# A change to a kernel

A Trainium2 kernel in raw Bass. Each change is traced through the code before it is run; then its result is given, and at the end why.

## The inputs

From the reference program:

~~~python
D_MODEL = 2048
BATCH = 1
SEQ = 256
DEPTH = 2
DEC_BATCH = 8
DEC_SEQ = 4
PAST_LEN = 2048
PAGE_SIZE = 128
EXPAND = 2
D_INNER = EXPAND * D_MODEL
N_AB = (DEPTH + 1) // 2
N_C = DEPTH // 2
CHUNK = 64
EPS = 1e-6
GLA_WIDTH = D_INNER // 2
GLA_HEADS = 4
GLA_DK = GLA_WIDTH // 2 // GLA_HEADS
GLA_DV = GLA_WIDTH // GLA_HEADS
GLA_QK = GLA_HEADS * GLA_DK
GLA_LOWRANK = 16
GLA_GATE_TEMP = 16.0
ML_WIDTH = D_INNER // 2
ML_HEADS = 4
ML_DK = ML_WIDTH // 2 // ML_HEADS
ML_DV = ML_WIDTH // ML_HEADS
ML_QK = ML_HEADS * ML_DK
ML_CONV = 4
AB_SPLITS = (GLA_QK, GLA_QK, GLA_WIDTH, GLA_WIDTH, GLA_LOWRANK,
             ML_QK, ML_QK, ML_WIDTH, ML_WIDTH, ML_WIDTH, ML_HEADS, ML_HEADS)
AB_IN = 2 * GLA_QK + 2 * GLA_WIDTH + GLA_LOWRANK + 2 * ML_QK + 3 * ML_WIDTH + 2 * ML_HEADS
SSD_HEAD_DIM = 64
SSD_HEADS = D_INNER // SSD_HEAD_DIM
SSD_GROUPS = 8
SSD_HPG = SSD_HEADS // SSD_GROUPS
SSD_STATE = 128
SSD_CONV = 4
SSD_CONV_DIM = D_INNER + 2 * SSD_GROUPS * SSD_STATE
~~~

The reference program's inputs, by name, type and shape:

~~~text
x_prompt: float32 [1, 256, 2048]
x_sample: float32 [8, 4, 2048]
state_gla: float32 [1, 8, 4, 256, 512]
state_mlstm_c: float32 [1, 8, 4, 256, 512]
state_mlstm_n: float32 [1, 8, 4, 256]
state_mlstm_m: float32 [1, 8, 4]
state_mlstm_conv: float32 [1, 8, 3, 2048]
state_ssm: float32 [1, 8, 64, 64, 128]
state_ssm_conv: float32 [1, 8, 3, 6144]
norm_ab: float32 [1, 2048]
w_in_ab: float32 [1, 2048, 14360]
gla_w_a2: float32 [1, 16, 1024]
gla_b_a: float32 [1, 1024]
gla_norm: float32 [1, 2048]
mlstm_conv_w: float32 [1, 4, 2048]
mlstm_conv_b: float32 [1, 2048]
mlstm_b_i: float32 [1, 4]
mlstm_b_f: float32 [1, 4]
mlstm_norm: float32 [1, 2048]
w_out_ab: float32 [1, 4096, 2048]
norm_c: float32 [1, 2048]
w_in_c: float32 [1, 2048, 10304]
ssd_conv_w: float32 [1, 4, 6144]
ssd_conv_b: float32 [1, 6144]
ssd_dt_bias: float32 [1, 64]
ssd_a_log: float32 [1, 64]
ssd_d: float32 [1, 64]
ssd_norm: float32 [1, 4096]
w_out_c: float32 [1, 4096, 2048]
final_norm: float32 [2048]
~~~

## The kernel

This version passes the check below. Parts that the changes do not touch are left out, as marked.

~~~python
from contextlib import ExitStack
import concourse.bass as bass
import numpy as np
from concourse import mybir
from concourse.alu_op_type import AluOpType as ALU
F32 = mybir.dt.float32
F32R = mybir.dt.float32r
U32 = mybir.dt.uint32
ACT = mybir.ActivationFunctionType
P = 128
D = 2048
TP, NB, TD = 256, 8, 4
TS = NB * TD
T = TP + TS
S0 = TP
KT = D // P
# ... lines 17 to 22 left out
EPS = 1e-6
# ... lines 24 to 26 left out
C_NAB, C_NC, C_FN, C_GN, C_MN, C_BA, C_MCB = 0, 16, 32, 48, 64, 80, 88
# ... lines 28 to 33 left out
        self.eng, self.sem, self.n = eng, sem, 0
    def then_wait(self, ins):
        ins.then_inc(self.sem, 1)
        self.n += 1
        self.eng.wait_ge(self.sem, self.n)
# ... lines 39 to 41 left out
class Core:
    def __init__(self, nc, ctx):
        self.nc, self.ctx = nc, ctx
        sb, ps = self.sb, self.ps
        self.xn_hi = sb("xn_hi", [P, KT, T], F32R)
        self.xn_lo = sb("xn_lo", [P, KT, T], F32R)
# ... lines 48 to 50 left out
        self.ident = sb("ident", [P, P])
        self.ones = sb("ones", [P, P])
        self.tri = sb("tri", [P, P])
        self.smask = sb("smask", [P, TS])
        self.seg = sb("seg", [P, NB])
        self.fold = sb("fold", [P, TS])
        self.keep = sb("keep", [P, T])
        self.parT = sb("parT", [P, 640])
        self.bank = [ps(f"bank{i}", [P, 512]) for i in range(8)]
    def sb(self, name, shape, dt=F32, ctx=None):
        return (ctx or self.ctx).enter_context(self.nc.sbuf_tensor(name, shape, dt))
# ... lines 62 to 66 left out
def load_unit(sp, core, ws, quad, j, src):
    sp.wait_ge(ws["split"], quad * UNITS + (j + 1))
    sp.sem_inc(ws["turns"], 1)
    sp.dma_start(core.w_raw[:, j % RAW], src).then_inc(ws["arrived"][j % RAW], 16)
def split_hi_unit(act, core, ws, quad, j):
    act.wait_ge(ws["arrived"][j % RAW], quad * (16 * UNITS // RAW) + 16 * (j // RAW + 1))
    act.wait_ge(ws["used"], quad * UNITS + (j + 1))
    act.activation(core.w_hi[:, j], core.w_raw[:, j % RAW], ACT.Copy).then_inc(ws["hi"], 1)
def split_lo_unit(dve, core, ws, quad, j):
    dve.wait_ge(ws["hi"], quad * UNITS + (j + 1))
    dve.tensor_tensor(core.w_lo[:, j], core.w_raw[:, j % RAW], core.w_hi[:, j].bitcast(F32),
                      ALU.subtract).then_inc(ws["split"], 1)
# ... lines 79 to 90 left out
def split_hi(act, core, ws, quad):
    for j in range(UNITS):
        split_hi_unit(act, core, ws, quad, j)
# ... lines 94 to 96 left out
def rsqrt_act(act, out, var, steps):
    steps.then_wait(act.activation(out, var, ACT.Ln))
    return act.activation(out, out, ACT.Exp, scale=-0.5)
def rsqrt_newton(dve, r, var, tmp, steps):
    steps.then_wait(dve.tensor_tensor(tmp, r, r, ALU.mult))
    steps.then_wait(dve.scalar_tensor_tensor(tmp, tmp, -0.5, var, ALU.mult, ALU.mult))
    return dve.scalar_tensor_tensor(r, tmp, 1.5, r, ALU.add, ALU.mult)
# ... lines 104 to 107 left out
class NormJob:
    def __init__(self, core, sem, tag, xT, wcol, sq, var, r, tmp, y=None):
        self.core, self.xT, self.wcol, self.y = core, xT, wcol, y
        self.sq, self.var, self.r, self.tmp = sq, var, r, tmp
        self.ready, self.squared, self.scaled, self.high, self.var_ok, self.r0, self.done, self.sq_free, self.total = (
            sem(f"{tag}_{n}") for n in "x_ready squared scaled high variance r_first normed sq_free total".split())
        self.root = sem(f"{tag}_root")
        self.stored = [sem(f"{tag}_x_stored{q}") for q in range(KT // 4)]
    def store(self, sp, dst, q):
        sp.wait_ge(self.ready, 4 * q + 4)
        sp.dma_start(dst[:, 4 * q:4 * q + 4], self.xT[:, 4 * q:4 * q + 4]).then_inc(self.stored[q], 16)
    def scalar_square(self, act, k, wait):
        if k >= 4:
            act.wait_ge(self.sq_free, k - 3)
        act.wait_ge(self.ready, wait)
        act.activation(self.sq[:, k % 4], self.xT[:, k], ACT.Square).then_inc(self.squared, 1)
    def vector_sum(self, dve, k, slot):
        dve.wait_ge(self.squared, k + 1)
        if isinstance(k, int) and k == 0:
            dve.tensor_copy(self.tmp[:], self.sq[:, slot]).then_inc(self.sq_free, 1)
        else:
            dve.wait_ge(self.sq_free, k)
            dve.tensor_tensor(self.tmp[:], self.tmp[:], self.sq[:, slot], ALU.add).then_inc(self.sq_free, 1)
    def tensor_columns(self, pe, bank):
        pe.wait_ge(self.sq_free, KT)
        one = self.core.ones[:, 0:2]
        pe.matmul(bank[:, 0:2], self.tmp[:, 0:P], one, start=True, stop=True)
        pe.matmul(bank[:, 2:4], self.tmp[:, P:2 * P], one, start=True, stop=True)
        pe.matmul(bank[:, 4:6], self.tmp[:, S0 - P + TS:T], one, start=True, stop=True)
        pe.matmul(bank[0:TS, 4:6], self.tmp[:, S0:T], one, start=True, stop=True).then_inc(self.total, 1)
    def vector_columns(self, dve, bank, steps):
        var, r = self.var[:, 0:6], self.r[:, 0:6]
        dve.wait_ge(self.total, 1)
        dve.tensor_scalar(var, bank[:, 0:6], 1.0 / D, EPS, ALU.mult, ALU.add).then_inc(self.var_ok, 1)
        dve.wait_ge(self.r0, 1)
        rsqrt_newton(dve, r, var, self.var[:, 16:22], steps).then_inc(self.root, 1)
    def scalar_columns(self, act, steps):
        act.wait_ge(self.var_ok, 1)
        rsqrt_act(act, self.r[:, 0:6], self.var[:, 0:6], steps).then_inc(self.r0, 1)
    def tensor_total(self, pe, bank):
        pe.wait_ge(self.sq_free, KT)
        pe.matmul(bank[:, 0:T], self.core.ones[:], self.tmp[:], start=True, stop=True).then_inc(self.total, 1)
    def scalar_r(self, act, steps, then=None):
        act.wait_ge(self.var_ok, 1)
        rsqrt_act(act, self.r[:], self.var[:], steps).then_inc(self.r0, 1)
        if then is not None:
            then()
        if self.y is None:
            for i in range(0, KT, 4):
                act.wait_ge(self.scaled, i // 4 + 1)
                act.activation(self.core.xn_hi[:, i:i + 4], self.xT[:, i:i + 4], ACT.Copy).then_inc(self.high, 1)
    def vector(self, dve, bank, steps, between=None):
        dve.wait_ge(self.total, 1)
        dve.tensor_scalar(self.var[:], bank[:, 0:T], 1.0 / D, EPS, ALU.mult, ALU.add).then_inc(self.var_ok, 1)
        if between is not None:
            between()
        dve.wait_ge(self.r0, 1)
        steps.then_wait(rsqrt_newton(dve, self.r[:], self.var[:], self.tmp[:], steps))
        c = self.core
        for k in range(KT):
            if self.y is None and k % 4 == 0:
                dve.wait_ge(self.stored[k // 4], 16)
            w = c.parT[:, self.wcol + k:self.wcol + k + 1]
            x = self.xT[:, k]
            ins = dve.scalar_tensor_tensor(x, x, w, self.r[:], ALU.mult, ALU.mult)
            if self.y is not None:
                ins.then_inc(self.done, 1)
            elif k % 4 == 3:
                ins.then_inc(self.scaled, 1)
            if self.y is None and k % 4 == 3 and k > 3:
# ... lines 178 to 187 stand in the diff
        if k % 4 == 0:
            pe.wait_ge(normed, k // 4 + 1)
        pe.matmul(out, hi[:, k], core.xn_hi[:, k], start=k == 0, stop=False)
        pe.matmul(out, hi[:, k], core.xn_lo[:, k], start=False, stop=False)
        ins = pe.matmul(out, lo[:, k], core.xn_hi[:, k], start=False, stop=k == KT - 1)
    ins.then_inc(done, 1)
def gate_weights(core, ctx):
    return [core.sb("gate_" + n, [P, KT, 96], d, ctx) for n, d in (("w", F32), ("w_hi", F32R), ("w_lo", F32R))]
def setup(nc, core, io, scr, ws, gw):
    with ExitStack() as tmp:
        sb = lambda n, s, d=F32: core.sb(n, s, d, tmp)
        sem = lambda n: nc.alloc_semaphore(name="su_" + n)
        xr = sb("x_rows", [P, 3, D])
        xT = sb("su_xT", [P, KT, T])
# ... lines 202 to 208 stand in the diff
        ppar, msteps, gw_in, gw_hi, gw_lo, prod = (sem(n) for n in "par_pe pool gate_w_in gate_w_hi gate_w_lo product".split())
        norm = NormJob(core, sem, "norm", xT, C_NAB, sq, var, r, t1)
        block = tmp.enter_context(nc.Block())
        rows = lambda ap: ap.rearrange("o (t c) -> (o t) c", c=P)
        plan = [(rows(io["norm_ab"]), 0, 0), (rows(io["norm_c"]), 0, 16),
                (io["final_norm"].rearrange("(t c) -> t c", c=P), 0, 32), (rows(io["gla_norm"]), 0, 48),
                (rows(io["mlstm_norm"]), 0, 64), (rows(io["gla_b_a"]), 0, 80), (rows(io["mlstm_conv_b"]), 0, 88),
                (io["mlstm_conv_w"].rearrange("o k (t c) -> (o k t) c", c=P), 1, 0), (rows(io["ssd_norm"]), 1, 64),
                (io["ssd_conv_w"][:, 0:2].rearrange("o k (t c) -> (o k t) c", c=P), 2, 0),
                (io["ssd_conv_w"][:, 2:4].rearrange("o k (t c) -> (o k t) c", c=P), 3, 0),
                (rows(io["ssd_conv_b"]), 4, 0)]
        @block.sync
        def _(sp):
            for q in range(4):
                c = slice(q * D // 4, (q + 1) * D // 4)
                for j in range(2):
                    sp.dma_start(xr[:, j, c], io["x_prompt"][0, j * P:(j + 1) * P, c]).then_inc(x_in[q], 16)
                sp.dma_start(xr[0:TS, 2, c], io["x_sample"].rearrange("b t c -> (b t) c")[:, c]).then_inc(x_in[q], 16)
            wq = io["w_in_ab"][0].rearrange("(k p) c -> p k c", p=P)
            for j in range(UNITS):
                sp.dma_start(core.w_raw[:, j], wq[:, UK * j:UK * j + UK, 0:GW]).then_inc(ws["arrived"][j], 16)
            for q in range(KT // 4):
                norm.store(sp, scr["x0T"], q)
        @block.gpsimd
        def _(pool):
            pool.memset(gw[0][:], 0.0).then_inc(msteps, 1)
            pool.memset(core.ident[:], 0.0)
            pool.memset(core.tri[:], 1.0)
            pool.memset(core.smask[:], 1.0)
            pool.memset(segw[:], 1.0).then_inc(msteps, 1)
            pool.wait_ge(msteps, 2)
            pool.affine_select(out=core.ident[:], in_=core.ident[:], compare_op=ALU.not_equal, fill=1.0,
                               base=0, pattern=[[-1, P]], channel_multiplier=1)
            pool.affine_select(out=core.tri[:], in_=core.tri[:], compare_op=ALU.is_ge, fill=0.0,
                               base=0, pattern=[[1, P]], channel_multiplier=-1)
            sm, sg = samples(core.smask[:]), segw[:]
            pool.affine_select(out=sm, in_=sm, compare_op=ALU.is_ge, fill=0.0, base=96,
                               pattern=[[TD, NB], [1, TD]], channel_multiplier=-1)
            pool.affine_select(out=sg, in_=sg, compare_op=ALU.is_ge, fill=0.0, base=0,
                               pattern=[[-TS, 4], [-TD, NB]], channel_multiplier=1).then_inc(msteps, 1)
            pool.wait_ge(msteps, 3)
            pool.affine_select(out=sm, in_=sm, compare_op=ALU.is_ge, fill=0.0, base=-96,
                               pattern=[[-TD, NB], [0, TD]], channel_multiplier=1)
            pool.affine_select(out=sg, in_=sg, compare_op=ALU.is_ge, fill=0.0, base=TD - 1,
                               pattern=[[TS, 4], [TD, NB]], channel_multiplier=-1).then_inc(made, 1)
            for src, slot, row in plan[6:]:
                pool.dma_start(par[row:row + src.shape[0], slot], src).then_inc(p_in_pool, 16)
            wv = io["w_in_ab"][0].rearrange("(k p) c -> p k c", p=P)
            for c, src, n in ((0, 6144, 16), (32, 14352, 4), (64, 14356, 4)):
                pool.dma_start(gw[0][:, :, c:c + n], wv[:, :, src:src + n]).then_inc(gw_in, 16)
        @block.vector
        def _(dve):
            st = Steps(dve, dve_s)
            dve.memset(core.ones[:], 1.0)
# ... lines 263 to 295 stand in the diff
        @block.scalar
        def _(act):
            st = Steps(act, act_s)
# ... lines 299 to 313 stand in the diff
                if k >= 4:
                    pe.wait_ge(norm.ready, k - 3)
                c = slice(k * P, (k + 1) * P)
                b = core.bank[k % 4]
# ... lines 318 to 330 stand in the diff
def layer0_buffers(core, ctx):
    sb = lambda n, s, d=F32: core.sb(n, s, d, ctx)
    return dict(hist=sb("ml_history", [P, 16, 24]),
                acol=sb("ml_a_cols", [P, 3, 4]), dcol=sb("ml_decay_cols", [NB, 4]),
                nrow=sb("ml_n_rows", [NB, 4 * DK]), nT=sb("ml_nT", [P, 8, NB]))
class Gates0:
    def __init__(self, core, sem, io, out, scr, g, ctx, skip, gap):
        self.core, self.io, self.out, self.scr, self.g = core, io, out, scr, g
        sb = lambda n, s, d=F32: core.sb("g0_" + n, s, d, ctx)
        sb("skip", [P, skip // 4])
        self.au, self.mn = sb("abs_u", [P, 8, T]), sb("min_u", [P, 8, T])
        self.crow = sb("ml_conv_rows", [24, 2048])
        self.wa, self.agT = sb("w_a2", [16, 4 * DK]), sb("agT", [16, T])
        self.bif, self.m0, self.dex = sb("ml_bias", [4, 8]), sb("ml_m0", [4, NB]), sb("dec_exp", [4, NB])
# ... lines 345 to 369 left out
    def scalar(self, act, at, st):
# ... lines 371 to 378 left out
        if at == (1, 0):
            st.then_wait(act.activation(self.au[:], self.au[:], ACT.Exp, scale=-1.0))
            act.wait_ge(self.rows_d, 1)
            act.activation(self.dex[:], self.R[:, R_DEC:R_N], ACT.Exp).then_inc(self.dx_d, 1)
        if at == (1, 1):
            act.activation(self.au[:], self.au[:], ACT.Ln, bias=1.0).then_inc(self.sp_d, 1)
    def tensor(self, pe, at):
        core, B = self.core, self.core.bank
# ... lines 387 to 394 left out
        if at == (0, 3):
            pe.wait_ge(self.n_in, 32)
            pe.wait_ge(self.u_d, 8)
            for t in range(16):
                pe.transpose(B[5][:, 24 * t:24 * t + 24], self.crow[:, t * P:(t + 1) * P], core.ident[0:24, 0:24])
            for t in range(8):
                i = pe.transpose(B[6][:, NB * t:NB * t + NB], self.g["nrow"][:, t * P:(t + 1) * P], core.ident[0:NB, 0:NB])
            i.then_inc(self.tps, 1)
        if at == (1, 3):
            pe.wait_ge(self.dx_d, 1)
            for j in range(3):
                pe.transpose(B[7][:, 4 * j:4 * j + 4], self.apad[:, j * P:(j + 1) * P], core.ident[0:4, 0:4])
            pe.transpose(B[7][0:NB, 16:20], self.dex[:], core.ident[0:4, 0:4]).then_inc(self.tps, 1)
    def vector(self, dve, at, st):
        core, g, B = self.core, self.g, self.core.bank
        ir, fr, fa, fc, a, am, M, m, big = (self.ir, self.fr, self.fa, self.fc, self.a, self.am, self.M, self.m, self.big)
        m0, R, apad, mn, au = self.m0, self.R, self.apad, self.mn, self.au
        if at is None:
            st.then_wait(dve.tensor_scalar(big[:], core.keep[0:4, :], 1.0, 3.0e38, ALU.subtract, ALU.mult))
# ... lines 414 to 419 left out
        if at in ((0, 0), (0, 1)):
            for t in ((0, 1, 2, 3), (4, 5, 6, 7))[at[1]]:
                dve.wait_ge(self.gps, t + 1)
                dve.tensor_scalar(mn[:, t], B[4 + t % 3][:, 0:T], core.parT[:, C_BA + t:C_BA + t + 1], None, ALU.add
                                  ).then_inc(self.u_d, 1)
        if at == (0, 2):
            dve.wait_ge(self.fu_d, 1)
            dve.wait_ge(self.fl_d, 1)
            st.then_wait(dve.scalar_tensor_tensor(fr[:], fr[:], 0.0, fa[:], ALU.min, ALU.subtract))
            st.then_wait(dve.tensor_tensor_scan(fc[:], core.keep[0:4, :], fr[:], 0.0, ALU.mult, ALU.add))
            dve.memset(apad[:, TP:384], 0.0)
            st.then_wait(dve.tensor_tensor(a[:], ir[:], fc[:], ALU.subtract))
# ... lines 432 to 436 left out
        if at == (0, 3):
# ... lines 438 to 440 left out
            last = Ms[:, :, TD - 1:TD].broadcast_to([4, NB, TD])
            dve.tensor_scalar(R[:, R_NM:R_EM], M[:], -1.0, None, ALU.mult)
            dve.tensor_scalar(R[:, R_EM:R_AL], m[:], -1.0, None, ALU.mult)
            dve.tensor_scalar(R[:, R_AL:R_AL + TP], a[:, 0:TP], M[:, TP - 1:TP], None, ALU.subtract)
            dve.tensor_tensor(samples(R[:, R_AL + TP:R_M0]), samples(a[:, S0:T]), last, ALU.subtract)
            dve.tensor_tensor(samples(R[:, R_M0:R_DEC]), m0[:].unsqueeze(2).broadcast_to([4, NB, TD]), Ms, ALU.subtract)
            dve.tensor_tensor(R[:, R_DEC:R_N], m0[:], Ms[:, :, TD - 1], ALU.subtract).then_inc(self.rows_d, 1)
        if at == (1, 3):
            dve.wait_ge(self.sp_d, 1)
            st.then_wait(dve.scalar_tensor_tensor(mn[:], mn[:], 0.0, au[:], ALU.min, ALU.subtract))
# ... lines 451 to 462 left out
def ab_mixers(nc, core, io, out, scr, g, ws):
    with ExitStack() as tmp:
        sb = lambda n, s, d=F32: core.sb(n, s, d, tmp)
        sem = lambda n: nc.alloc_semaphore(name="ab_" + n)
# ... lines 467 to 470 left out
        skip = ahead - 4 * (2 * KT * T)
# ... lines 472 to 487 left out
        sq, tz, cy, cth = wide[:, 0, :, 0:T], wide[:, 1, :, 0:T], wide[:, 0], wide[:, 1]
        var, r, t1 = (sb(n, [P, T]) for n in ("var", "r", "t1"))
        rden = t1
# ... lines 491 to 494 left out
        names = ("gb_in gb_used proj_free gates_taken qk_used e0 e_exp e_exps e_tanh ml_conv ml_rows_in ml_rows_used tail_rows tail_turned "
                 "tail_copied tail_out att att_done v_turned v_rows k_turned k_rows k_rest den den_read o_psum o_out o_sq rms var_ok r_first "
# ... lines 497 to 506 left out
        gw = sb("out_dt_w", [P, KT, 64])
        cqf = cq[:].rearrange("p m c -> p (m c)")
        op.place([cqf[:, c:c + 2 * T].rearrange("p (m t) -> p m t", t=T) for c in (0, 2 * T)] + [Ek[:], kf[:]], *bufs[:2])
        rest = OutRest(nc, core, sem, io, out, scr, op, gw, *bufs[2:], None)
        block = tmp.enter_context(nc.Block())
        B = core.bank
# ... lines 513 to 536 left out
        def load_head(sp, ml, h, q0, first=0):
# ... lines 538 to 542 left out
        def _(sp):
# ... lines 544 to 573 left out
            rest.sync(sp)
# ... lines 575 to 580 left out
        def load_state(pool, ml, h, H, b):
            src = (sm_in if ml else sg_in)[b, bass.ds(h, 1)]
            if not (isinstance(H, int) and H == 0):
                pool_wait(pool, st_out[b], H * 16)
            pool.dma_start(state[:, b], tiles_of(src)).then_inc(st_in[b], 16)
# ... lines 586 to 622 left out
        def _(pool):
# ... lines 624 to 642 left out
            rest.gpsimd(pool)
        def t_att(pe, ml, h, H):
# ... lines 645 to 667 left out
            for j in range(2):
                for f in range(4):
                    pe.transpose(B[5 + j][:, f * P:(f + 1) * P], act_b[:, v0 + f, j * P:(j + 1) * P], core.ident[:])
            if ml:
                pe.wait_ge(s["tail_copied"], h + 1)
            for f in range(4):
                i = pe.transpose(B[7][:, f * P:(f + 1) * P], vs4[:, f], core.ident[:])
            i.then_inc(s["v_turned"], 1)
        def t_krows(pe, ml, h, H):
            pe.wait_ge(s["v_rows"], H + 1)
            for j in range(2):
                for kt in range(2):
                    pe.transpose(B[5][:, (2 * j + kt) * P:(2 * j + kt + 1) * P], kf[:, kt, j * P:(j + 1) * P], core.ident[:])
            for kt in range(2):
                i = pe.transpose(B[6][:, kt * P:(kt + 1) * P], ks4[:, kt], core.ident[:])
            i.then_inc(s["k_turned"], 1)
            pe.wait_ge(s["att_done"], H + 1)
            if ml:
                mm = lambda *a, **k: pe.matmul(*a, skip_group_check=True, **k)
                mm(B[4][:, 0:256], core.ones[:], att[:, 0:256], start=True, stop=False)
# ... lines 688 to 710 left out
        def t_pv(pe, ml, h, H):
# ... lines 712 to 716 left out
            for f in range(4):
# ... lines 718 to 721 left out
                mm(bk[:, S0:T], state_rows(ml)[:, c], core.fold[:], start=False, stop=True).then_inc(s["o_psum"], 1)
        def t_rms(pe, ml, h, H):
# ... lines 724 to 734 left out
            pe.matmul(B[6][:, 0:T], core.ones[:], sq[:, 0], start=True, stop=True).then_inc(s["rms"], 1)
        def t_update(pe, ml, h, H, i0, i1):
            if i0 == 0:
                pe.wait_ge(s["pstate_out"], H + 1)
                pe.wait_ge(s["var_ok"], H + 1)
# ... lines 740 to 829 left out
        def a_part(act, slot, ml, h, H, st):
            if slot == 0:
# ... lines 832 to 836 left out
                act.activation(vs[96:128], B[7][96:128, :], ACT.Copy).then_inc(s["v_rows"], 1)
                if ml:
                    act.wait_ge(s["o_ready"], H)
                    act.activation(sq, act_b[:, 4:8], ACT.Tanh, scale=0.5).then_inc(s["tanh_o"], 1)
# ... lines 841 to 843 left out
            if slot == 1:
# ... lines 845 to 848 left out
                act.activation(state_rows(ml), B[7][:, :], ACT.Copy).then_inc(s["state_rows"], 1)
            if slot == 2:
                if not ml:
                    for f in range(4):
# ... lines 853 to 855 left out
                        act.activation(oT[:, f], B[4 + f][:, 0:T], ACT.Copy).then_inc(s["o_out"], 1)
# ... lines 857 to 859 left out
                act.activation(sq, oT[:], ACT.Square).then_inc(s["o_sq"], 1)
            if slot == 3:
# ... lines 862 to 865 left out
                act.activation(pst[:, 1], B[5][:, :], ACT.Copy).then_inc(s["pstate_out"], 1)
                act.wait_ge(s["var_ok"], H + 1)
                rsqrt_act(act, r[:], var[:], st).then_inc(s["r_first"], 1)
# ... lines 869 to 929 left out
        def v_gla_factors(dve, h, st):
# ... lines 931 to 933 left out
            prod = lambda c0, n, x: dve.tensor_tensor(DD[:, :, c0:c0 + n], DD[:, :, c0:c0 + n], x, ALU.mult)
# ... lines 935 to 945 left out
        def v_stacks(dve, ml, h, H, st):
            for stack, x, order in ((ks4, kf[:, :, S0:T], (0, 0, 1)), (vs4, act_b[:, (0 if ml else 4):(4 if ml else 8), S0:T], (0, 1, 0))):
# ... lines 948 to 953 left out
                st.then_wait(dve.tensor_tensor(r4[:, :, TS * i:TS * i + TS], x, stack[:, :, 0:TS], ALU.subtract))
# ... lines 955 to 1001 left out
        def v_ml_factors(dve, h, st):
# ... lines 1003 to 1006 left out
            st.then_wait(dve.tensor_tensor(qe[:], qv[:, :, S0:T], mlb[:, R_M0:R_DEC].unsqueeze(1).broadcast_to([P, 2, TS]), ALU.mult))
# ... lines 1008 to 1019 left out
        def v_part(dve, slot, ml, h, H, st):
            if slot == 0:
# ... lines 1022 to 1040 left out
                st.then_wait(dve.tensor_scalar(wn[:], core.parT[:, bass.ds(h * 4 + c0, 4)], 0.5, None, ALU.mult))
            if slot == 1:
# ... lines 1043 to 1046 left out
                dve.tensor_tensor(k3m[:], B[6][0:96, 0:DK].unsqueeze(1).broadcast_to([96, NB, DK]),
                                  core.seg[0:96].unsqueeze(2).broadcast_to([96, NB, DK]), ALU.mult).then_inc(s["k_rows"], 1)
# ... lines 1049 to 1054 left out
            if slot == 2 and ml:
# ... lines 1056 to 1061 left out
                dve.scalar_tensor_tensor(oT[:], sq, 1.0, oT[:], ALU.add, ALU.mult).then_inc(s["k_rest"], 1)
            if slot == 3:
                dve.wait_ge(s["o_sq"], H + 1)
                st.then_wait(dve.tensor_tensor(sq[:, 0:2], sq[:, 0:2], sq[:, 2:4], ALU.add))
                dve.tensor_tensor(sq[:, 0], sq[:, 0], sq[:, 1], ALU.add).then_inc(s["sq_sum"], 1)
                dve.wait_ge(s["rms"], H + 1)
                dve.tensor_scalar(var[:], B[6][:, 0:T], 1.0 / DV, EPS, ALU.mult, ALU.add).then_inc(s["var_ok"], 1)
# ... lines 1069 to 1078 left out
                st.then_wait(rsqrt_newton(dve, r[:], var[:], t1[:], st))
# ... lines 1080 to 1106 left out
        def _(dve):
# ... lines 1108 to 1111 left out
            for ml, h, q0, sml, sh, H in turns(dve):
# ... lines 1113 to 1155 left out
                if ml:
                    dve.wait_ge(s["upd_done"], h * UPD + (4 * UPD + 4))
                    st.then_wait(dve.tensor_copy(dec[:], mlb[:, R_DEC:R_N].unsqueeze(1).broadcast_to([P, 2, NB])))
# ... lines 1159 to 1162 left out
class OutProj:
    def __init__(self, core, sem, io, scr, ws, last, par0):
        self.core, self.ws, self.last, self.par0 = core, ws, last, par0
# ... lines 1166 to 1170 left out
        self.x_in = [sem(f"out_x_in{i}") for i in range(4)]
# ... lines 1172 to 1186 left out
    def high_o(self, act, c):
        hi, lo = self.chunk(c)
        act.wait_ge(self.o_in[c], 16)
        act.activation(hi, lo.bitcast(F32), ACT.Copy).then_inc(self.o_high, 1)
    def low_o(self, dve, c):
        hi, lo = self.chunk(c)
        dve.wait_ge(self.o_high, c + 1)
        dve.tensor_tensor(lo, lo.bitcast(F32), hi.bitcast(F32), ALU.subtract).then_inc(self.o_split, 1)
    def load_x(self, sp, og):
        if og >= 4:
            sp.wait_ge(self.x_out[og % 4], 16)
        sp.dma_start(self.slots[og % 4], self.x_src[:, 2 * og:2 * og + 2]).then_inc(self.x_in[og % 4], 16)
# ... lines 1199 to 1201 left out
    def project(self, pe, n, j):
# ... lines 1203 to 1206 left out
        par = (n + self.par0) % 2 if isinstance(n, int) else None
        project_unit(pe, c, self.ws, n + self.q0, j, hi, lo, 0, self.pairs[par], True, True)
    def add_half(self, dve, og):
        dve.wait_ge(self.ws["used"], (self.q0 + og + 2) * UNITS)
        dve.wait_ge(self.x_in[og % 4], 16 * (og // 4 + 1))
# ... lines 1212 to 1215 left out
class OutRest:
    def __init__(self, nc, core, sem, io, out, scr, op, gw, xT, sq, var, r, t1, rows):
        self.nc, self.core, self.io, self.out, self.scr, self.op, self.gw = nc, core, io, out, scr, op, gw
        self.last, self.q0, self.xT, self.sq = op.last, op.q0 + OG, xT, sq
# ... lines 1220 to 1223 left out
        self.x_in, self.dve_s, self.act_s, self.turned = (sem("rest_" + n) for n in "x_in dve act turned".split())
        self.y_rows = [sem("rest_y_rows_vector"), sem("rest_y_rows_scalar")]
        self.gw_in, self.gw_hi, self.gw_lo, self.prod = (sem("rest_" + n) for n in "gate_w_in gate_w_hi gate_w_lo product".split())
        self.wh, self.wl = (x[:].rearrange("p k t -> p (k t)")[:, 0:KT * 64].rearrange("p (k c) -> p k c", c=64)
                            for x in (op.o2_hi, op.o2_lo))
        self.norm = NormJob(core, sem, "rest_norm", xT, C_FN if self.last else C_NC, sq, var, r, t1, xT if self.last else None)
    def sync(self, sp):
        op, norm, io, out = self.op, self.norm, self.io, self.out
# ... lines 1232 to 1257 left out
    def gpsimd(self, pool):
        for i in range(4):
            pool.wait_ge(self.op.x_out[i], 32)
        pool.dma_start(self.xT[:], self.scr["xhT"]).then_inc(self.x_in, 16)
        if self.gw is not None:
            pool.dma_start(self.gw[:], self.io["w_in_c"][0].rearrange("(k p) c -> p k c", p=P)[:, :, 10240:10304]).then_inc(self.gw_in, 16)
            pool.wait_ge(self.gw_in, 16)
    def t_group(self, pe, og, par):
# ... lines 1266 to 1268 left out
        else:
            pe.wait_ge(self.norm.ready, og * 2 - 2)
# ... lines 1271 to 1274 left out
    def tensor(self, pe):
        core, norm = self.core, self.norm
# ... lines 1277 to 1287 left out
        else:
# ... lines 1289 to 1292 left out
            pe.wait_ge(self.gw_lo, 1)
            gate_product(pe, core, self.wh, self.wl, B[4][0:64, 0:T], norm.done, self.prod)
    def t_rows(self, pe, f, m0, m1):
        core = self.core
# ... lines 1297 to 1306 left out
    def raw_rows(self, act, f):
        for j in range(3):
# ... lines 1309 to 1311 left out
            act.activation(self.rows[0:k, n], self.core.bank[5 + j][0:k, :], ACT.Copy).then_inc(self.raw, 1)
    def a_weigh(self, act, n):
        for k in (n, n + 1):
            act.wait_ge(self.norm.squared, k + 1)
            act.activation(self.xT[:, k], self.xT[:, k], ACT.Copy, scale=self.core.parT[:, C_FN + k:C_FN + k + 1]
                           ).then_inc(self.weighed, 1)
    def rows_out(self, eng, scaled, n):
        k = P if n % 3 < 2 else TS
        if n < 9:
            eng.wait_ge(self.raw, n + 1)
            src = self.rows[0:k, n]
        else:
            eng.wait_ge(self.turned, n + 1)
            src = self.core.bank[5 + n % 3][0:k, :]
        scaled(self.rows[0:k, n], src, self.norm.r[0:k, 2 * (n % 3):2 * (n % 3) + 1]).then_inc(self.y_rows[n % 2], 1)
    def a_squares(self, act, tiles, n):
        norm = self.norm
        for i in range(2):
            if not (isinstance(n, int) and n < 4):
                act.wait_ge(norm.sq_free, n + i - 3)
            act.wait_ge(norm.ready, n + i + 1)
            slot = (n + i) % 4 if isinstance(n, int) else tiles[1] + i
            act.activation(self.sq[:, slot:slot + 1], self.xT[:, bass.ds(n + i, 1)], ACT.Square).then_inc(norm.squared, 1)
    def scalar(self, act):
        core, ws, q0, norm = self.core, self.op.ws, self.q0, self.norm
        st = Steps(act, self.act_s)
        if self.last:
# ... lines 1339 to 1346 left out
            act.wait_ge(norm.root, 1)
# ... lines 1348 to 1362 left out
        act.activation(self.wh, self.gw[:], ACT.Copy).then_inc(self.gw_hi, 1)
        norm.scalar_r(act, st)
    def v_group(self, dve, og, par):
        op, norm = self.op, self.norm
        dve.wait_ge(op.ws["used"], og * UNITS + (self.q0 + 2) * UNITS)
        for m in range(2):
            x = self.xT[:, bass.ds(og * 2 + m, 1)].rearrange("p o t -> p (o t)")
            dve.tensor_tensor(x, op.pairs[(par + op.par0) % 2][m][:, 0:T], x, ALU.add).then_inc(norm.ready, 1)
# ... lines 1371 to 1373 left out
    def vector(self, dve):
        core, ws, q0, norm = self.core, self.op.ws, self.q0, self.norm
        st = Steps(dve, self.dve_s)
        for og in range(2):
            split_lo(dve, core, ws, q0 + og + 1)
            if og == 0:
                dve.wait_ge(self.x_in, 16)
            if og:
                self.v_sums(dve, 0, 0)
            self.v_group(dve, og, og)
        with dve.Fori(1, OG // 2 - 1) as pr:
            for par in range(2):
                split_lo(dve, core, ws, pr * 2 + (q0 + par + 1))
                self.v_sums(dve, pr * 4 + (2 * par - 2), 2 - 2 * par)
                self.v_group(dve, pr * 2 + par, par)
        for og in (OG - 2, OG - 1):
            if not (self.last and og == OG - 1):
                split_lo(dve, core, ws, q0 + og + 1)
            self.v_sums(dve, 2 * og - 2, 2 - 2 * (og % 2))
            self.v_group(dve, og, og % 2)
        self.v_sums(dve, KT - 2, 2)
        if self.last:
            norm.vector_columns(dve, core.bank[4], st)
            dve.wait_ge(norm.root, 1)
            for n in range(0, 12, 2):
                self.rows_out(dve, lambda o, i, r: dve.tensor_scalar(o, i, r, None, ALU.mult), n)
            return
        def gate_low():
            dve.wait_ge(self.gw_hi, 1)
            dve.tensor_tensor(self.wl, self.gw[:], self.wh.bitcast(F32), ALU.subtract).then_inc(self.gw_lo, 1)
        norm.vector(dve, core.bank[4], st, gate_low)
        dve.wait_ge(norm.done, KT // 4)
def rest_buffers(core, tag, ctx, last, skip):
    sb = lambda n, s, d=F32: core.sb(f"{tag}_{n}", s, d, ctx)
# ... lines 1408 to 1410 left out
    xT, sq = sb("xT", [P, KT, T]), sb("sq", [P, 4, T])
    var, r, t1 = (sb(n, [P, T]) for n in ("var", "r", "t1"))
# ... lines 1413 to 1416 left out
class Gates1:
    def __init__(self, core, sem, io, scr, g, ctx, gap):
        self.core, self.io, self.scr, self.g = core, io, scr, g
        sb = lambda n, s, d=F32: core.sb("g1_" + n, s, d, ctx)
        self.crow, self.par = sb("conv_rows", [24, 6144]), sb("params", [64, 8])
# ... lines 1422 to 1428 left out
    def sync(self, sp):
        io = self.io
        sp.dma_start(self.par[:, 0:1], io["ssd_dt_bias"].rearrange("o h -> h o")).then_inc(self.s_in, 16)
        sp.dma_start(self.par[:, 1:2], io["ssd_a_log"].rearrange("o h -> h o")).then_inc(self.s_in, 16)
# ... lines 1433 to 1453 left out
        core, B = self.core, self.core.bank
# ... lines 1455 to 1467 left out
    def vector(self, dve, k, st):
        core, g, B = self.core, self.g, self.core.bank
        par, dt, au, c, keep2, wx = self.par, self.dt, self.au, self.c, self.keep2, self.wx
        pad, we, tot = self.pad, self.we, self.tot
        cs = samples(c[:, S0:T])
        if k is None:
            dve.memset(pad[:], 0.0)
            st.then_wait(dve.tensor_copy(keep2[:], core.keep[0:64]))
            dve.memset(keep2[:, P:P + 1], 0.0)
            dve.wait_ge(self.s_in, 32)
            dve.tensor_scalar(dt[:], B[4][0:64, 0:T], par[:, 0:1], None, ALU.add).then_inc(self.u_d, 1)
        if k == 1:
            dve.wait_ge(self.sp_d, 1)
            st.then_wait(dve.scalar_tensor_tensor(dt[:], dt[:], 0.0, au[:], ALU.max, ALU.add))
            st.then_wait(dve.tensor_scalar(c[:], dt[:], par[:, 1:2], None, ALU.mult))
            st.then_wait(dve.tensor_tensor_scan(c[:], keep2[:], c[:], 0.0, ALU.mult, ALU.add))
            dve.tensor_scalar(au[:], c[:], -1.0, None, ALU.mult).then_inc(self.nc_d, 1)
            dve.tensor_scalar(we[:, TS:2 * TS], c[:, S0:T], -1.0, None, ALU.mult)
            st.then_wait(dve.tensor_tensor(tot[:, 0:1], c[:, P - 1:P], c[:, TP - 1:TP], ALU.add))
            dve.tensor_scalar(wx[:, 0:P], c[:, 0:P], tot[:, 0:1], None, ALU.subtract)
            dve.tensor_scalar(wx[:, P:TP], c[:, P:TP], c[:, TP - 1:TP], None, ALU.subtract)
            dve.tensor_tensor(samples(wx[:, S0:T]), cs, cs[:, :, TD - 1:TD].broadcast_to([64, NB, TD]), ALU.subtract
                              ).then_inc(self.wx_d, 1)
        if k == 2:
            dve.tensor_copy(pad[:, 0:TP], c[:, 0:TP])
            dve.tensor_copy(pad[:, K_CS * P + 96:K_CS * P + P], c[:, S0:T])
            dve.tensor_scalar(pad[:, K_C01 * P:K_C01 * P + P], c[:, 0:P], c[:, P - 1:P], None, ALU.subtract)
            dve.tensor_copy(pad[:, K_D0 * P:K_D0 * P + TP], dt[:, 0:TP])
            dve.tensor_copy(pad[:, K_DS * P + 96:K_DS * P + P], dt[:, S0:T])
        if k == 3:
            dve.wait_ge(self.wx_e, 1)
            dve.tensor_tensor(pad[:, K_W0 * P:K_W0 * P + TP], wx[:, 0:TP], dt[:, 0:TP], ALU.mult)
            dve.tensor_copy(pad[:, K_ES * P:K_ES * P + P].rearrange("p (g t) -> p g t", g=4),
                            we[:, TS:2 * TS].unsqueeze(1).broadcast_to([64, 4, TS]))
            dve.tensor_tensor(we[:, 0:TS], wx[:, S0:T], dt[:, S0:T], ALU.mult).then_inc(self.pad_d, 1)
        if k == 4:
            dve.wait_ge(self.turned, 1)
            for i in range(3):
                ins = dve.tensor_copy(g["hist"][:, 16 * i:16 * i + 16].rearrange("p t c -> p (t c)"), B[5 + i][:, 0:384])
            ins.then_inc(self.hist, 1)
        if k == 6:
            dve.wait_ge(self.turned, 2)
            dve.tensor_copy(g["cols"][:, 0:8].rearrange("p n h -> p (n h)"), B[5][:, :])
            dve.tensor_copy(g["cols"][:, 8:K_N].rearrange("p n h -> p (n h)"), B[6][:, 0:64 * (K_N - 8)]).then_inc(self.done, 1)
def ssd_mixer(nc, core, io, out, scr, g, ws):
    with ExitStack() as tmp:
        sb = lambda n, s, d=F32: core.sb("ssd_" + n, s, d, tmp)
        sem = lambda n: nc.alloc_semaphore(name="ssd_" + n)
# ... lines 1516 to 1518 left out
        zt, sq = nb[:, 4:8], nb[:, 0:4]
# ... lines 1520 to 1538 left out
        var, r, t1 = (sb(n, [P, T]) for n in ("var", "r", "t1"))
# ... lines 1540 to 1547 left out
        full = [sem(f"bank{4 + i}_full") for i in range(4)]
        free = [sem(f"bank{4 + i}_free") for i in range(4)]
# ... lines 1550 to 1557 left out
        rest = OutRest(nc, core, sem, io, out, scr, op, None, *bufs[2:], rows)
# ... lines 1559 to 1730 left out
        def t_brow(pe, G):
# ... lines 1732 to 1735 left out
            pe.transpose(bk[0:96, 256:384], bstack[:], core.ident[:]).then_inc(full_, 1)
# ... lines 1737 to 1792 left out
        def t_rms(pe, G):
# ... lines 1794 to 1796 left out
            pe.matmul(bk[:, 0:T], core.ones[:], sq[:, 0], start=True, stop=True).then_inc(full_, 1)
# ... lines 1798 to 1875 left out
        def a_step(act, k, G, st):
            if k == 1:
                bk = wait_full(act, "stack", G)
                act.activation(xw3[:], bk[0:96, :], ACT.Copy)
                act.activation(xsr[96:128], bk[96:128, :], ACT.Copy).then_inc(free[at("stack", 0)[0]], 1)
            if k == 2:
                bk = wait_full(act, "brow", G)
                act.activation(brow[:].rearrange("p j n -> p (j n)"), bk[:, 0:256], ACT.Copy).then_inc(s["brow"], 1)
            for b in {2: (0,), 3: (1, 2), 4: (3,), 7: (4, 5), 8: (6,), 9: (7,)}.get(k, ()):
# ... lines 1885 to 1889 left out
                act.activation(turned[b % 4], bk[:, :], ACT.Copy).then_inc(free[at(f"st{b}", 0)[0]], 1)
# ... lines 1891 to 1905 left out
            if k == 13:
                bk = wait_full(act, "pstate", G)
                act.wait_ge(s["pst_stored"], G * 16)
                act.activation(pst[:].rearrange("p q n -> p (q n)"), bk[:, :], ACT.Copy).then_inc(s["pst_out"], 1)
                act.wait_ge(s["pst_out"], G + 1)
                act.sem_inc(free[0], 1)
            if 13 <= k <= 16:
                q = k - 13
                act.wait_ge(s["gated"], G * 4 + (q + 1))
                act.activation(sq[:, q], y[:, q], ACT.Square, scale=0.5).then_inc(s["squared"], 1)
            if k == 19:
                act.wait_ge(free[0], at("rms", G)[1] + 1)
                rsqrt_act(act, r[:], var[:], st).then_inc(s["r_first"], 1)
        def a_prep(act, k, gg, st):
            if k in TAIL_STEPS:
# ... lines 1921 to 1926 left out
                act.activation(tailr[:, n0:n0 + n], bk[0:27, 0:n], ACT.Copy).then_inc(free[0], 1)
# ... lines 1928 to 1969 left out
        def v_prep(dve, k, gg, st):
# ... lines 1971 to 1999 left out
            if k == 17:
# ... lines 2001 to 2008 left out
                xs = xbc[:, 0:4, S0:T]
                dve.tensor_copy(stack[:, :, 96:128], xs)
                st.then_wait(dve.tensor_tensor(inter[:], xs, we[:, :, 0:TS], ALU.mult))
# ... lines 2012 to 2020 left out
                dve.tensor_tensor(bh[:, TS:2 * TS], b_, bstack[:, 0:TS], ALU.subtract).then_inc(s["stacks"], 1)
# ... lines 2022 to 2057 left out
        def v_step(dve, k, G, st):
            if k == 0:
# ... lines 2060 to 2062 left out
                st.then_wait(dve.tensor_copy(dd[:], core.parT[:, bass.ds(G * 4 + C_D, 4)]))
                v_x(dve, 0, G)
                v_x(dve, 1, G)
            if k == 1:
# ... lines 2067 to 2073 left out
                dve.tensor_tensor(xsr[96:128].rearrange("p (h c) -> p h c", c=64), xsr[96:128].rearrange("p (h c) -> p h c", c=64),
                                  cc[96:128, K_DS].unsqueeze(2).broadcast_to([32, 8, 64]), ALU.mult).then_inc(s["xsd"], 1)
            if k == 2:
                dve.wait_ge(s["brow"], G + 1)
                bk = wait_full(dve, "brow", G)
                dve.tensor_tensor(b3m[:], bk[0:96, 256:384].unsqueeze(1).broadcast_to([96, NB, P]),
                                  core.seg[0:96].unsqueeze(2).broadcast_to([96, NB, P]), ALU.mult).then_inc(free[at("brow", 0)[0]], 1)
# ... lines 2081 to 2093 left out
            if k == 11:
                bk = wait_full(dve, "inter", G)
                dve.tensor_tensor(irows.rearrange("p (h c) -> p h c", c=64), bk[:].rearrange("p (h c) -> p h c", c=64),
                                  cc[:, K_ES].unsqueeze(2).broadcast_to([P, 8, 64]), ALU.mult).then_inc(free[0], 1)
# ... lines 2098 to 2162 left out
def program(nc, io, out):
    with ExitStack() as ctx:
        ctx.enter_context(nc.allow_non_contiguous_dma(reason="a few columns of gates"))
        core = Core(nc, ctx)
        scr = {n: nc.dram_tensor(f"scr_{n}", s, F32).ap() for n, s in
               (("x0T", [P, KT, T]), ("x1T", [P, KT, T]), ("xhT", [P, KT, T]), ("oT", [P, 32, T]), ("gcum", [P, 8, T]), ("ml_rows", [4, R_N]),
                ("negc", [SSD_H, T]), ("we", [SSD_H, 2 * TS]))}
        ws = weight_sems(lambda n: ctx.enter_context(nc.semaphore(n)), "all")
        with ExitStack() as layer:
            g = layer0_buffers(core, layer)
            with ExitStack() as early:
                gw = gate_weights(core, early)
# ... lines 2175 to 2191 left out
def kernel(**inputs):
# ... lines 2193 to 2196 left out
    for name in _INS:
        a = np.ascontiguousarray(inputs[name])
        arrays[f"in_{name}"] = a
        io[name] = nc.dram_tensor(f"in_{name}", a.shape, mybir.dt.from_np(a.dtype), kind="ExternalInput").ap()
# ... lines 2201 to 2204 left out
~~~

## The check

Each version is built for the chip and then run in the instruction-level simulator with its race detector on. The run must end, and the outputs must be finite and agree with the reference within bounds. A version can fail by a data race, a semaphore race, a deadlock, NaN or inf, wrong values, a read of memory that it has not written, or a refusal by the build. The simulator fills memory that was never written with NaN and refuses most reads of bytes that still belong to an earlier tile.

## Change 1, to the kernel above

~~~diff
--- before.py
+++ after.py
@@ -178,10 +178,11 @@
                 self.rest(dve, k - 7)
         if self.y is None:
             self.rest(dve, KT - 4)
-    def rest(self, dve, k):
+    def rest(self, dve, k, src=None):
         c = self.core
         dve.wait_ge(self.high, k // 4 + 1)
-        dve.tensor_tensor(c.xn_lo[:, k:k + 4], self.xT[:, k:k + 4], c.xn_hi[:, k:k + 4].bitcast(F32), ALU.subtract
+        src = self.xT if src is None else src
+        dve.tensor_tensor(c.xn_lo[:, k:k + 4], src[:, k:k + 4], c.xn_hi[:, k:k + 4].bitcast(F32), ALU.subtract
                           ).then_inc(self.done, 1)
 def gate_product(pe, core, hi, lo, out, normed, done):
     for k in range(KT):
@@ -202,7 +203,9 @@
         par = sb("par_rows", [P, 5, P])
         dsk = sb("d_skip", [32, 2])
         segw = sb("seg_wide", [P, 4, NB])
-        sq, var, r, t1 = sb("su_sq", [P, 4, T]), sb("su_var", [P, T]), sb("su_r", [P, T]), sb("su_t", [P, T])
+        sq, var, r, t1 = sb("su_sq", [P, 2, 512]), sb("su_var", [P, 4]), sb("su_r", [P, T]), sb("su_t", [P, 4])
+        xs, acc, rc, diag = sb("su_scaled", [P, KT, T]), sb("su_sums", [P, 4, 4]), sb("su_root", [P, 4]), sb("su_diag", [P, 3, P])
+        acc_ok, rows_sq, diag_ok, spread = (sem(n) for n in ("sums_clear", "rows_squared", "diag", "root_spread"))
         x_in = [sem(f"x_in{q}") for q in range(4)]
         p_in, p_in_pool, made, dve_s, act_s, dex, tr, par_t = (
             sem(n) for n in ("par_in", "par_in_pool", "masks", "dve", "act", "d_wide", "x_turned", "par_turned"))
@@ -263,33 +266,57 @@
             st.then_wait(dve.memset(core.keep[:], 1.0))
             dve.memset(core.keep[:, 0:1], 0.0)
             dve.memset(samples(core.keep[:, S0:T])[:, :, 0:1], 0.0)
+            dve.memset(acc[:], 1.0).then_inc(acc_ok, 1)
+            dve.wait_ge(made, 1)
+            for q in range(1, 4):
+                st.then_wait(dve.tensor_tensor(segw[:, 0], segw[:, 0], segw[:, q], ALU.add))
+            dve.tensor_copy(core.seg[:], segw[:, 0])
+            st.then_wait(dve.tensor_copy(core.fold[:], core.ident[:, 0:TS]))
+            for q in range(1, 4):
+                st.then_wait(dve.tensor_tensor(core.fold[:], core.fold[:], core.ident[:, TS * q:TS * q + TS], ALU.add))
+            def parameters(s):
+                n = (104, 128, 96, 96, 48)[s]
+                dve.wait_ge(ppar, s + 1)
+                dve.tensor_copy(core.parT[:, s * P:s * P + n], core.bank[6 + s % 2][:, (s // 2) * P:(s // 2) * P + n]
+                                ).then_inc(par_t, 1)
             for k in range(KT):
                 dve.wait_ge(tr, k + 1)
                 dve.tensor_copy(xT[:, k], core.bank[k % 4][:, 0:T]).then_inc(norm.ready, 1)
-                if k >= 2:
-                    norm.vector_sum(dve, k - 2, (k - 2) % 4)
-            norm.vector_sum(dve, KT - 2, 2)
-            norm.vector_sum(dve, KT - 1, 3)
-            def masks_and_parameters():
-                dve.wait_ge(p_in, 16 * 7)
-                dve.wait_ge(p_in_pool, 16 * (len(plan) - 6))
-                dve.tensor_copy(par[96:128, 1].rearrange("p (two c) -> p two c", two=2),
-                                dsk[:].unsqueeze(2).broadcast_to([32, 2, 64])).then_inc(dex, 1)
-                dve.wait_ge(made, 1)
-                for q in range(1, 4):
-                    st.then_wait(dve.tensor_tensor(segw[:, 0], segw[:, 0], segw[:, q], ALU.add))
-                dve.tensor_copy(core.seg[:], segw[:, 0])
-                st.then_wait(dve.tensor_copy(core.fold[:], core.ident[:, 0:TS]))
-                for q in range(1, 4):
-                    st.then_wait(dve.tensor_tensor(core.fold[:], core.fold[:], core.ident[:, TS * q:TS * q + TS], ALU.add))
-                for s, n in ((0, 104), (1, 128), (2, 96), (3, 96), (4, 48)):
-                    dve.wait_ge(ppar, s + 1)
-                    dve.tensor_copy(core.parT[:, s * P:s * P + n], core.bank[6 + s % 2][:, (s // 2) * P:(s // 2) * P + n]
-                                    ).then_inc(par_t, 1)
-                dve.wait_ge(par_t, 5)
-                dve.wait_ge(gw_hi, 1)
-                dve.tensor_tensor(gw[2][:], gw[0][:], gw[1][:].bitcast(F32), ALU.subtract).then_inc(gw_lo, 1)
-            norm.vector(dve, core.bank[4], st, masks_and_parameters)
+                if k == 9:
+                    dve.wait_ge(p_in, 16 * 7)
+                    dve.wait_ge(p_in_pool, 16 * (len(plan) - 6))
+                    dve.tensor_copy(par[96:128, 1].rearrange("p (two c) -> p two c", two=2),
+                                    dsk[:].unsqueeze(2).broadcast_to([32, 2, 64])).then_inc(dex, 1)
+                if k == 11:
+                    dve.wait_ge(rows_sq, 12)
+                    st.then_wait(dve.tensor_tensor(acc[:, 0:2], acc[:, 0:2], acc[:, 2:4], ALU.add))
+                    st.then_wait(dve.tensor_tensor(acc[:, 0], acc[:, 0], acc[:, 1], ALU.add))
+                    dve.tensor_scalar(var[:], acc[:, 0], 1.0 / D, EPS, ALU.mult, ALU.add).then_inc(norm.var_ok, 1)
+                if k == 13:
+                    parameters(0)
+                    parameters(1)
+                if k == 14:
+                    dve.wait_ge(norm.r0, 1)
+                    st.then_wait(rsqrt_newton(dve, rc[:], var[:], t1[:], st))
+                    for j, n in enumerate((P, P, TS)):
+                        ins = dve.tensor_scalar(diag[0:n, j, 0:n], core.ident[0:n, 0:n], rc[0:n, j:j + 1], None, ALU.mult)
+                    ins.then_inc(diag_ok, 1)
+            parameters(2)
+            parameters(3)
+            parameters(4)
+            dve.wait_ge(par_t, 5)
+            dve.wait_ge(spread, 1)
+            st.then_wait(dve.tensor_copy(r[:], core.bank[4][:, 0:T]))
+            for k in range(KT):
+                ins = dve.scalar_tensor_tensor(xs[:, k], xT[:, k], core.parT[:, C_NAB + k:C_NAB + k + 1], r[:], ALU.mult, ALU.mult)
+                if k % 4 == 3:
+                    ins.then_inc(norm.scaled, 1)
+                if k == 3:
+                    dve.wait_ge(gw_hi, 1)
+                    dve.tensor_tensor(gw[2][:], gw[0][:], gw[1][:].bitcast(F32), ALU.subtract).then_inc(gw_lo, 1)
+                if k % 4 == 3 and k > 3:
+                    norm.rest(dve, k - 7, xs)
+            norm.rest(dve, KT - 4, xs)
             dve.sem_inc(ws["split"], RAW)
             split_lo(dve, core, ws, 0)
             dve.wait_ge(norm.done, KT // 4)
@@ -299,15 +326,31 @@
             for src, slot, row in plan[:6]:
                 act.dma_start(par[row:row + src.shape[0], slot], src).then_inc(p_in, 16)
             act.dma_start(dsk[:], io["ssd_d"].rearrange("o (t two) -> (o t) two", two=2)).then_inc(p_in, 16)
-            for k in range(KT):
-                norm.scalar_square(act, k, k + 1)
+            act.wait_ge(acc_ok, 1)
+            for q in range(4):
+                act.wait_ge(x_in[q], 48)
+                for j, n in enumerate((P, P, TS)):
+                    if 3 * q + j >= 2:
+                        act.wait_ge(rows_sq, 3 * q + j - 1)
+                    act.activation(sq[0:n, (3 * q + j) % 2], xr[0:n, j, q * 512:(q + 1) * 512], ACT.Square,
+                                   accum_out=acc[0:n, q, j:j + 1]).then_inc(rows_sq, 1)
+            act.wait_ge(norm.var_ok, 1)
+            rsqrt_act(act, rc[:], var[:], st).then_inc(norm.r0, 1)
             act.wait_ge(gw_in, 48)
             act.activation(gw[1][:], gw[0][:], ACT.Copy).then_inc(gw_hi, 1)
             act.sem_inc(ws["used"], UNITS)
-            norm.scalar_r(act, st, lambda: split_hi(act, core, ws, 0))
+            for g in range(4):
+                act.wait_ge(norm.scaled, g + 1)
+                act.activation(core.xn_hi[:, 4 * g:4 * g + 4], xs[:, 4 * g:4 * g + 4], ACT.Copy).then_inc(norm.high, 1)
+            split_hi(act, core, ws, 0)
         @block.tensor
         def _(pe):
             pe.wait_ge(made, 1)
+            def parameters(s, n):
+                if s >= 2:
+                    pe.wait_ge(par_t, s - 1)
+                pe.transpose(core.bank[6 + s % 2][:, (s // 2) * P:(s // 2) * P + n], par[0:n, s],
+                             core.ident[0:n, 0:n]).then_inc(ppar, 1)
             for k in range(KT):
                 if k % 4 == 0:
                     pe.wait_ge(x_in[k // 4], 48)
@@ -318,13 +361,17 @@
                 pe.transpose(b[:, 0:P], xr[:, 0, c], core.ident[:])
                 pe.transpose(b[:, P:2 * P], xr[:, 1, c], core.ident[:])
                 pe.transpose(b[:, S0:T], xr[0:TS, 2, c], core.ident[0:TS, 0:TS]).then_inc(tr, 1)
-            norm.tensor_total(pe, core.bank[4])
-            pe.wait_ge(dex, 1)
-            for s, n in ((0, 104), (1, 128), (2, 96), (3, 96), (4, 48)):
-                if s >= 2:
-                    pe.wait_ge(par_t, s - 1)
-                pe.transpose(core.bank[6 + s % 2][:, (s // 2) * P:(s // 2) * P + n], par[0:n, s],
-                             core.ident[0:n, 0:n]).then_inc(ppar, 1)
+                if k == 12:
+                    pe.wait_ge(dex, 1)
+                    parameters(0, 104)
+                    parameters(1, 128)
+            parameters(2, 96)
+            parameters(3, 96)
+            parameters(4, 48)
+            pe.wait_ge(diag_ok, 1)
+            pe.matmul(core.bank[4][:, 0:P], core.ones[:], diag[:, 0], start=True, stop=True)
+            pe.matmul(core.bank[4][:, P:2 * P], core.ones[:], diag[:, 1], start=True, stop=True)
+            pe.matmul(core.bank[4][:, S0:T], core.ones[0:TS, :], diag[0:TS, 2, 0:TS], start=True, stop=True).then_inc(spread, 1)
             pe.wait_ge(gw_lo, 1)
             gate_product(pe, core, gw[1], gw[2], core.bank[7][0:96, 0:T], norm.done, prod)
 R_NM, R_EM, R_AL, R_M0, R_DEC, R_N = 0, T, 2 * T, 3 * T, 3 * T + TS, 3 * T + TS + NB
~~~

### Trace

1. Inventory, in diff order.
 - `NormJob.rest` gains `src`, default `self.xT`.
 - Setup buffers: `sq` becomes [P,2,512], `var` and `t1` become [P,4]. New are `xs` [P,16,288], `acc` [P,4,4], `rc` [P,4], `diag` [P,3,128], and semaphores `acc_ok, rows_sq, diag_ok, spread`.
 - Vector block: `acc` memset and masks come early. Parameter copies, the [P,4] variance, Newton and `diag` are interleaved in the k loop. `r` comes from bank 4, the scaling writes `xs`, and `norm.rest` gets `xs`. `norm.vector` and `vector_sum` are gone.
 - Scalar block: twelve row squares with `accum_out`, then `rsqrt_act` on [P,4], the gate split, `xn_hi` from `xs`, and `split_hi` last.
 - Tensor block: parameters 0 and 1 at k=12, 2 to 4 after the loop, three matmuls into bank 4, and `tensor_total` removed.

2. Row squares. With i = 3q+j, i=0 and 1 use slots 0 and 1 without a wait. i=2 waits `rows_sq` >= 1, so square 0 has finished with slot 0; i=11 waits >= 10, so square 9 has finished with slot 1. Each reads `xr[0:n, j, q*512:...]` after `x_in[q]` >= 48, the total of three loads. 512 fp32 fit the slot. `accum_out` puts one sum in `acc[0:n,q,j:j+1]`. The `acc` memset to 1.0 precedes through `acc_ok`, so column 3 and rows 32 to 127 of column 2 hold finite values. Could the sums add onto 1.0? The Trainium skill describes the sum along the free dim and does not mention seeding from the destination; no failure is shown here.

3. Variance at k=11. After `rows_sq` >= 12, `acc[:,0:2] += acc[:,2:4]`, then `acc[:,0] += acc[:,1]`, each under `st.then_wait`. `var` is [P,4] from `acc[:,0]`, [P,4]. The memset bytes read here are ordered through `acc_ok`, the scalar squares and `rows_sq`. Unused lanes have var near 4/2048, so Ln stays finite. Scalar waits `var_ok`, writes `rc` and raises `r0`; vector waits `r0` at k=14 and refines `rc` with `t1` [P,4]. Shapes agree and each hazard has a wait.

4. `diag` and bank 4. Does an unwritten byte get read? `diag[0:n,j,0:n]` is written whole for j=0 and 1, and 32x32 for j=2. The third matmul reads `ones[0:TS,:]` and `diag[0:TS,2,0:TS]`, exactly that. Output column n is the sum over p of diag[p,n] = rc[n], on all 128 rows, in columns 0:128, 128:256 and 256:288. Each matmul has start and stop; a later start clears bits in the bank but not data, as the Trainium skill's PSUM page states, and nothing accumulates. `core.ones` was memset by vector before `diag_ok`, which PE awaits; vector is strict FIFO. `spread` sits on the last matmul, and matmuls complete in order. Vector reads bank 4 only after it.

5. Deadlock trial. PE at k=12 needs `ready` >= 9, raises `tr` to 13, then awaits `dex`. Vector gives `dex` at k=9, after `tr` >= 10 and DMAs that scalar and pool issue without waiting on vector; `p_in` reaches 112 and `p_in_pool` 96. At k=11 vector awaits the squares, which need only `acc_ok` and loads. At k=13 vector needs `tr` 14, then `ppar` 2; PE did parameters 0 and 1 earlier and waits on nothing newer. PE k=15 needs `ready` 12. Parameters 2, 3, 4 need `par_t` 1, 2, 3; vector supplies 1 and 2 at k=13 and the third after copying s=2. `diag_ok` comes at k=14, `spread` follows, and vector goes on. No cycle.

6. Banks 6 and 7. s=2 writes bank 6 after `par_t` >= 1, when s=0 has been copied; s=3 writes bank 7 after >= 2; s=4 writes bank 6 after >= 3. `gate_product` enters bank 7 after `gw_lo`, which follows vector's wait for `par_t` 5. Banks 0 to 3 keep `pe.wait_ge(norm.ready, k - 3)`. No collision.

7. Scaling tail. `scaled` goes to 1 at k=3 before vector waits `gw_hi`; scalar raised `gw_hi` before waiting on `scaled`. `rest(0)` at k=7 needs `high` 1, given after `scaled` 1; `rest(12)` needs `high` 4. Does the moved `split_hi` starve `split_lo`? `used` was raised by UNITS before it and the w_raw loads are issued in SP's block, so it runs. `done` reaches 4, as PE and vector require.

8. Space grows by about 17 KiB, mostly `xs` at 18432 bytes. The sizes of `w_raw`, `w_hi` and `w_lo` are left out, so no total can be formed.

9. Waits lost with `norm.vector`. It held `wait_ge(total,1)`, `wait_ge(r0,1)`, and, for `y is None`, `dve.wait_ge(self.stored[k // 4], 16)`. The first two have replacements: `spread` and `r0`. The third has none. Is it still needed? In this block `xT` is no longer overwritten, because the scaling writes `xs`, so that immediate overwrite hazard is gone.

10. Yet SP still runs `norm.store(sp, scr["x0T"], q)`: four DMAs reading `xT[:,4q:4q+4]` and writing DRAM, each raising `stored[q]` by 16. These are SP's last instructions in the block, and no wait on `stored` follows there. `norm` is local to `setup`, so no later function can name these semaphores. Previously vector's four waits made every store complete before `norm.done`.

11. Does the end of the Block close it? `dma_start` completes asynchronously; the Trainium skill says the ordering available is the completion semaphore, and that sharing an engine or queue is no substitute. No printed line awaits these DMAs at block exit.

12. What comes after. `xT` belongs to `tmp`, released when `setup` returns, so later SBUF buffers may take those bytes while a store still reads them. `scr["x0T"]` is the layer's input saved for the residual. `load_x` fetches `self.x_src[:, 2*og:2*og+2]`; the line assigning `x_src` is left out, but the stored array exists to be read back. No wait on `stored` orders that load after the store's write either. Real time would probably let the store land, so values may be right, but no wait on `stored` orders the accesses.

13. Weighing. Arithmetic, semaphore counts and banks hold. Seeding of `accum_out` and total space remain small uncertainties. The dropped `stored` wait is on every schedule: no wait on `stored` stands between the x0T stores and the reuse of `xT` or the later DRAM read. The forecast is a data race reported by the detector.

Verdict before the run: it fails with a data race (chance of passing: 12 in 100).

### Result

The version failed with a semaphore race.

~~~text
SemaphoreRace: Pool (I-440) clears semaphore 140:su_norm_x_stored0 from 16 to 0 but is not ordered after these increments of it, which may then land after it:
  SP (I-69) (incremented it to 16)
~~~

## Trying a fix

Steps 9 to 11 name it: Pool's clear (I-440) of su_norm_x_stored0 has no order after the increment to 16 by SP's store (I-69). The repair tried here awaits all four stored semaphores inside the block; SP, after issuing the last store, holds up no computing engine.

~~~diff
--- before.py
+++ after.py
@@ -233,4 +233,6 @@
             for q in range(KT // 4):
                 norm.store(sp, scr["x0T"], q)
+            for q in range(KT // 4):
+                sp.wait_ge(norm.stored[q], 16)
         @block.gpsimd
         def _(pool):
~~~

Each of the four semaphores receives exactly one increment of 16, so the waits end and the stores have landed before SP leaves the block. The stores need only norm.ready up to 16, which vector raises without waiting on SP beyond loads already issued, so no cycle arises. No space is added. What remains is a second fault hidden behind this message, such as wrong sums from accum_out or a missing order in a left-out part. Chance of passing: 86 in 100.

The patched version passed the check.

The run confirms that four waits at SP end the reported race and uncover no second fault; the patched version was not run on a chip. The patch cures the fault and takes nothing back of the change. "Holds up no computing engine" is true only of work inside the block: the block's end now comes after the stores, as it did before the change. Vector, beside `dve.wait_ge(norm.done, KT // 4)`, could hold the waits as well (not run).

## Why change 1 failed

Before the change, `norm.vector` waited for the full 16 of each `stored` semaphore, so vector could not finish its part of the block until every store had landed. SP finishing its instructions does not finish a DMA it issued: the ordering that was missing here is a wait for the full increment of the completion semaphore, which step 11 names. On a chip nothing would have ordered a late increment against the clear, nor a late store against reuse of `xT`'s bytes; harm is possible but depends on timing (not run).

The trace in hindsight. Steps 9 to 12 found the cause. The error is in step 13 and the verdict, which followed only the data accesses of step 12 (`xT` released with `tmp`, `scr["x0T"]` read back) and forecast a data race. Step 10 came close with "no later function can name these semaphores". A semaphore that goes out of use may be cleared, as the message shows, so an unordered increment is a fault in itself, whether or not the bytes are touched again. The printed lines show `nc.alloc_semaphore(name="su_" + n)` inside `setup`; they do not print the clear. The check lists a semaphore race apart from a data race.

No race on the data accesses named in step 12 was reported by the run; the patched version's waits cover the stores' completion as well.

To carry over. When a rewrite stops calling a helper that waited on a DMA's completion semaphore while the DMA stays, check who still waits for its full count in order before the semaphore is cleared and before the bytes are used again; if nobody does, the increment can race with the semaphore's clear even when no data is reused.
